# A change to a kernel

A Trainium2 kernel in raw Bass. Each change is traced through the code before it is run; then its result is given, and at the end why.

## The inputs

From the reference program:

~~~python
D_MODEL = 1024
BATCH = 1
SEQ = 512
DEPTH = 2
N_MIXERS = 2
N_GDN_LAYERS = (DEPTH + 1) // 2
N_DIFF_LAYERS = DEPTH // 2
GDN_HEADS = 8
GDN_DK = 128
GDN_DV = 128
GDN_QK = GDN_HEADS * GDN_DK
GDN_V = GDN_HEADS * GDN_DV
GDN_CONV = 4
GDN_CHUNK = 64
GDN_IN = 2 * GDN_QK + 2 * GDN_V + 2 * GDN_HEADS
DIFF_HEADS = 8
DIFF_HD = D_MODEL // (2 * DIFF_HEADS)
DIFF_IN = 3 * D_MODEL
DIFF_Q_BLOCK = 128
ROPE_THETA = 10000.0
FFN_HIDDEN = 2816
FFN_CONV = 3
DEEPNORM_ALPHA = (2.0 * DEPTH) ** 0.25
DEEPNORM_BETA = (8.0 * DEPTH) ** -0.25
LN_EPS = 1e-5
RMS_EPS = 1e-6
kernel_name = "hybrid_gdn_diffattn_convffn_deepnorm"
_drawn_inputs = setup_inputs
def setup_inputs(seed: int = 0) -> dict:
    key = jax.random.key(seed)
    ks = jax.random.split(key, 24)
    f32 = jnp.float32
    nrm = lambda k, shape, s: jax.random.normal(k, shape, f32) * s
    x = jax.random.normal(ks[0], (BATCH, SEQ, D_MODEL), f32)
    offset = jax.random.randint(ks[1], (BATCH, 1), 0, 4096, dtype=jnp.int32)
    positions = offset + jnp.arange(SEQ, dtype=jnp.int32)[None, :]
    ng, nd = N_GDN_LAYERS, N_DIFF_LAYERS
    conv_ch = 2 * GDN_QK + GDN_V
    dt = jnp.exp(jax.random.uniform(ks[2], (ng, GDN_HEADS), f32, math.log(1e-3), math.log(1e-1)))
    return {
        "x": x,
        "positions": positions,
        "gdn_w_in": nrm(ks[3], (ng, D_MODEL, GDN_IN), D_MODEL ** -0.5),
        "gdn_conv_w": nrm(ks[4], (ng, GDN_CONV, conv_ch), GDN_CONV ** -0.5),
        "gdn_a_log": jnp.log(jax.random.uniform(ks[5], (ng, GDN_HEADS), f32, 1.0, 16.0)),
        "gdn_dt_bias": dt + jnp.log(-jnp.expm1(-dt)),
        "gdn_norm_w": 1.0 + nrm(ks[6], (ng, GDN_DV), 0.02),
        "gdn_w_out": nrm(ks[7], (ng, GDN_V, D_MODEL), GDN_V ** -0.5 * DEEPNORM_BETA),
        "diff_w_in": nrm(ks[8], (nd, D_MODEL, DIFF_IN), D_MODEL ** -0.5),
        "diff_lam_q1": nrm(ks[9], (nd, DIFF_HD), 0.1),
        "diff_lam_k1": nrm(ks[10], (nd, DIFF_HD), 0.1),
        "diff_lam_q2": nrm(ks[11], (nd, DIFF_HD), 0.1),
        "diff_lam_k2": nrm(ks[12], (nd, DIFF_HD), 0.1),
        "diff_subln_w": 1.0 + nrm(ks[13], (nd, 2 * DIFF_HD), 0.02),
        "diff_w_out": nrm(ks[14], (nd, D_MODEL, D_MODEL), D_MODEL ** -0.5 * DEEPNORM_BETA),
        "ffn_w_up": nrm(ks[15], (DEPTH, D_MODEL, 2 * FFN_HIDDEN), D_MODEL ** -0.5),
        "ffn_conv_w": nrm(ks[16], (DEPTH, FFN_CONV, 2 * FFN_HIDDEN), FFN_CONV ** -0.5),
        "ffn_conv_b": nrm(ks[17], (DEPTH, 2 * FFN_HIDDEN), 0.01),
        "ffn_w_down": nrm(ks[18], (DEPTH, FFN_HIDDEN, D_MODEL), FFN_HIDDEN ** -0.5 * DEEPNORM_BETA),
        "ln_mix_g": 1.0 + nrm(ks[19], (DEPTH, D_MODEL), 0.02),
        "ln_mix_b": nrm(ks[20], (DEPTH, D_MODEL), 0.01),
        "ln_ffn_g": 1.0 + nrm(ks[21], (DEPTH, D_MODEL), 0.02),
        "ln_ffn_b": nrm(ks[22], (DEPTH, D_MODEL), 0.01),
    }
def setup_inputs(seed=0):
    import zlib
    import numpy as np
    out = dict(_drawn_inputs(seed))
    spreads = {}
    factors = {'gdn_norm_w': 24.165,
     'diff_lam_q1': 34.724,
     'diff_lam_k1': 50.096,
     'diff_lam_k2': 33.04,
     'diff_subln_w': 24.876,
     'ffn_conv_b': 8.0,
     'ln_mix_b': 3.1,
     'ln_ffn_b': 3.054,
     'diff_lam_q2': 8.0}
    for name, (base, spread) in spreads.items():
        noise = np.random.default_rng([zlib.crc32(name.encode()), seed]).standard_normal(out[name].shape)
        drawn = base * np.exp(spread * noise) if base else spread * noise
        out[name] = __import__('jax').numpy.asarray(drawn.astype(out[name].dtype))
    for name, factor in factors.items():
        out[name] = (out[name] * factor).astype(out[name].dtype)
    return out
~~~

## The kernel

This version passes the check below. Parts that the changes do not touch are left out, as marked.

~~~python
from contextlib import ExitStack
import math
import numpy as np
import concourse.bass as bass
from concourse import mybir
F32 = mybir.dt.float32
F32R = mybir.dt.float32r
I32 = mybir.dt.int32
ALU = mybir.AluOpType
ACT = mybir.ActivationFunctionType
AX = mybir.AxisListType
ds = bass.ds
P = 128
T = 512
NT = T // P
D = 1024
KT = D // P
# ... lines 18 to 20 left out
FFN = 2816
JT = FFN // P
DEPTH = 2
# ... lines 24 to 35 left out
DOWN_PARTS = [(0, 8), (8, 8), (16, 6)]
C_GDN_IN = 0
C_GDN_OUT = C_GDN_IN + 4 * HEADS
C_UP = [C_GDN_OUT + KT, 0]
# ... lines 40 to 43 left out
C_UP[1] = C_ATT_OUT + KT
# ... lines 45 to 47 left out
T_GDN_OUT = T_GDN_IN + 4 * HEADS
T_UP = [T_GDN_OUT + KT, 0]
T_DOWN = [T_UP[0] + 2 * JT, 0]
T_QK = T_DOWN[0] + KT
T_ATT_OUT = T_QK + 2 * HEADS
T_UP[1] = T_ATT_OUT + KT
T_DOWN[1] = T_UP[1] + 2 * JT
T_OUT = [T_GDN_OUT, T_DOWN[0], T_ATT_OUT, T_DOWN[1]]
BOTH = (0, 1)
def numbered(keys):
    return {k: i + 1 for i, k in enumerate(keys)}, len(keys)
# ... lines 59 to 61 left out
DVE_AT, DVE_N = numbered(["L", "T0a", "T0", "A", "Rw", "kd", "Rv"] + LV + ["S0", "S1", "S2", "o1", "og", "hi", "lo"])
ACT_AT, ACT_N = numbered(["er", "DD", "DT", "LT", "v0", "w", "v1", "v2", "v3", "sq", "ln", "rms"])
POOL_AT, POOL_N = numbered(["GU", "GL", "MB", "mD", "mDT", "qd", "TTa", "TT"])
# ... lines 65 to 68 left out
TWO_PI = 2.0 * math.pi
def two_pi_parts():
    rest, parts = TWO_PI, []
# ... lines 72 to 78 left out
def build(nc, a):
    ctx = ExitStack()
    with ctx:
        def sb(name, shape, dt=F32):
            return ctx.enter_context(nc.sbuf_tensor(name, shape, dt))
        def sem(name):
            return ctx.enter_context(nc.semaphore(name))
        xT = sb("xT", [P, KT, T])
        x_hi = sb("x_hi", [P, KT, T], F32R)
        x_lo = sb("x_lo", [P, KT, T], F32R)
        y_at = nc.sbuf_base
        yT = sb("yT", [P, KT, T])
        raw = sb("raw", [P, RAW, SLOT])
        w_hi = sb("w_hi", [P, 2, SLOT], F32R)
        w_lo = sb("w_lo", [P, 2, SLOT], F32R)
        u_hi = sb("u_hi", [P, JT, T], F32R)
        u_lo = sb("u_lo", [P, JT, T], F32R)
        scr = sb("scr", [P, 2, T])
        vec = sb("vec", [P, 5, P])
        cos = sb("cos", [P, T])
        sin = sb("sin", [P, T])
        ident = sb("ident", [P, P])
        upto = sb("upto", [P, P])
        after = sb("after", [P, P])
        level = sb("level", [P, 7, P])
        level1T = sb("level1T", [P, P])
        ones = sb("ones", [P, P])
        mean_d = sb("mean_d", [P, P])
        mean_h = sb("mean_h", [P, P])
        swap = sb("swap", [P, P])
        causal = sb("causal", [P, P])
        beta = sb("beta", [P, NT, HEADS])
        gdec = sb("gdec", [P, NT, HEADS])
        bege = sb("bege", [P, NT, HEADS])
        kdecs = sb("kdecs", [P, NT, HEADS])
        ab = sb("ab", [P, 2, NT, 2 * HEADS])
        heads_row = sb("heads_row", [P, 2, HEADS])
# ... lines 116 to 121 stand in the diff
        ul_at = uh_at + JT * T * 4
        free_at = {"x": x_hi_at, "y": y_at, "uh0": uh_at, "uh": uh_at + HEADS * T * 4, "ul": ul_at + HEADS * T * 4}
        def place(region, slot, name, shape, dt=F32):
            return nc.alloc_sbuf_tensor_at(name, shape, dt, offset=free_at[region] + slot * slot_bytes)
        x_in = place("uh0", 0, "x_in", [P, NT, D])
        rows = place("uh", 0, "rows", [P, 5, P])
# ... lines 128 to 133 left out
        sums = place("x", 0, "sums", [P, 2, T])
        sq_ln = place("x", 2, "sq_ln", [P, 2, T])
        acc_a = place("y", 0, "acc_a", [P, 2, T])
        acc_b = place("y", 2, "acc_b", [P, 2, T])
        qT, kT, vT, gT = ([place("y", 4 * e + i, f"{n}T{e}", [P, T]) for e in BOTH] for i, n in enumerate("qkvg"))
# ... lines 139 to 143 left out
        GL, GU, MB, ER, DT, DD, LT, TM, TT, RW, RV, QD = (pair(n, i) for i, n in enumerate(
            ["GL", "GU", "MB", "ER", "DT", "DD", "LT", "TM", "TT", "RW", "RV", "QD"]))
        PB, WN, KD, AT, LM = GL, GU, MB, DT, DD
# ... lines 147 to 162 left out
        bank = [ctx.enter_context(nc.psum_tensor(f"bank{i}", [P, T], F32)) for i in range(8)]
# ... lines 164 to 166 left out
        hi_ready, lo_ready, chunk_done = sem("hi_ready"), sem("lo_ready"), sem("chunk_done")
        bank_read = [sem("bank_read0"), sem("bank_read1")]
# ... lines 169 to 171 left out
        x_split = sem("x_split")
        x_hi_ready = sem("x_hi_ready")
# ... lines 174 to 178 left out
        d_pe, d_dve, d_act, d_pool = sem("d_pe"), sem("d_dve"), sem("d_act"), sem("d_pool")
        sq_ready, ln_summed = sem("sq_ready"), sem("ln_summed")
        ln_psum, ln_act, ln_dve, ln_pool = sem("ln_psum"), sem("ln_act"), sem("ln_dve"), sem("ln_pool")
        f_act, f_dve = sem("f_act"), sem("f_dve")
        v_psum, v_out = sem("v_psum"), sem("v_out")
        t_pe, t_dve, t_act, v_head = sem("t_pe"), sem("t_dve"), sem("t_act"), sem("v_head")
        rot_pe, rope_pool, rope_head = sem("rot_pe"), sem("rope_pool"), sem("rope_head")
        n_sq, n_sum, n_std, n_dve = sem("n_sq"), sem("n_sum"), sem("n_std"), sem("n_dve")
        def wait_read(eng, r, half_t):
            eng.wait_ge(bank_read[r % 2], half_t + 2)
# ... lines 189 to 203 left out
        bias_ln = eps[:, 1:2]
# ... lines 205 to 209 left out
        def split_hi(act, base, it, r):
# ... lines 211 to 213 left out
            nc.scalar.activation(w_hi[:, r % 2, :], raw[:, r % RAW, :], ACT.Copy).then_inc(hi_ready, 1)
# ... lines 215 to 218 left out
        def products(out, r, k0, n, total, rhs_hi, rhs_lo):
            hi = w_hi[:, r % 2, :].rearrange("p (k m) -> p k m", m=P)
            lo = w_lo[:, r % 2, :].rearrange("p (k m) -> p k m", m=P)
            for k in range(n):
                kk = k0 + k
# ... lines 224 to 229 left out
        def _(sp):
            def load(base, it, r, src, first=False):
                if not first:
                    sp.wait_ge(lo_ready, base + RAW * it + r - 3)
                nk, nn = src.shape[1], src.shape[2]
# ... lines 235 to 247 left out
            def load_down(l):
                with sp.Fori(0, 2) as it:
                    for r in range(12):
                        k0, n = DOWN_PARTS[r % 3]
# ... lines 252 to 279 left out
        def _(pool):
# ... lines 281 to 305 left out
            def made(ins):
                m[0] += 1
                ins.then_inc(masks_ready, 1)
# ... lines 309 to 337 left out
            def bc(t, h):
                return t[:, :, ds(h, 1)].to_broadcast([P, NT, P])
            def rep(mask):
                return mask.unsqueeze(1).to_broadcast([P, NT, P])
            pool.wait_ge(ab_dve, AB_DVE)
            pool.wait_ge(x_split, KT)
# ... lines 344 to 347 left out
            with pool.Fori(0, PAIRS) as it:
                for e in BOTH:
                    h = 2 * it + e
                    own = 1 + h * POOL_N
                    from_act = 1 + h * ACT_N
                    pool.wait_ge(d_dve, 1 + h * DVE_N)
# ... lines 354 to 357 left out
                    pool.wait_ge(d_pool, own + POOL_AT["MB"])
# ... lines 359 to 367 left out
                    nc.gpsimd.tensor_tensor(TT[e][:, :, :], LT[e][:, :, :], rep(level1T[:, :]),
                                            ALU.mult).then_inc(d_pool, 1)
                    pool.wait_ge(d_pool, own + POOL_AT["TTa"])
                    nc.gpsimd.tensor_tensor(TT[e][:, :, :], TT[e][:, :, :], rep(ident[:, :]),
                                            ALU.add).then_inc(d_pool, 1)
# ... lines 373 to 392 stand in the diff
                if i in (0, 2):
                    pool.wait_ge(chunk_done, C_GDN_OUT if i == 0 else C_ATT_OUT)
                else:
                    pool.wait_ge(chunk_done, C_DOWN[i // 2])
                ln_sums(i)
# ... lines 398 to 404 stand in the diff
                nc.gpsimd.tensor_tensor(rope1[kind][:, :], qk_raw[kind][:, :], cos[:, :],
                                        ALU.mult).then_inc(rope_pool, 1)
            def take_v(g):
                nc.gpsimd.tensor_copy(vh[:, :, :], v_tok[:, :, ds(g * P, P)]).then_inc(v_head, 1)
            rope_cos(0, 0)
            rope_cos(0, 1)
            take_v(0)
            with pool.Fori(0, HEADS - 1) as h:
# ... lines 413 to 419 left out
        def _(act):
            act.wait_ge(eps_ready, 1)
            for m in range(KT):
                act.wait_ge(turned, m + 1)
                nc.scalar.activation(xT[:, m, :], bank[m % 2][:, :], ACT.Copy).then_inc(x_hi_ready, 1)
                act.wait_ge(x_hi_ready, 2 * m + 1)
                nc.scalar.activation(x_hi[:, m, :], xT[:, m, :], ACT.Copy).then_inc(x_hi_ready, 1)
# ... lines 427 to 435 left out
            nc.scalar.activation(z, z, ACT.Ln, bias=ones[:, 0:1]).then_inc(ab_act, 1)
# ... lines 437 to 443 left out
            nc.scalar.activation(small[:, 2:4], small[:, 0:2], ACT.Exp).then_inc(lam_act, 1)
# ... lines 445 to 452 left out
            def silu(h, e, r):
                dst = (qT, kT, vT)[r - 1][e]
                wait_read(act, r, 2 * h + r // 2)
                nc.scalar.activation(dst[:, :], scr[:, r % 2, :], ACT.Silu).then_inc(in_act, 1)
                if r < 3:
                    act.wait_ge(in_act, 1 + IA_N * h + IA["qk"[r - 1] + " silu"])
                    nc.scalar.activation(sq_qk[r - 1][:, :], dst[:, :], ACT.Square).then_inc(in_act, 1)
            def norm_ln(h, e, i):
                act.wait_ge(in_sums, 2 * h + i + 1)
                nc.scalar.activation(sq_qk[i][:, :], X(e, i)[:, :], ACT.Ln, bias=bias_rms).then_inc(in_act, 1)
# ... lines 463 to 465 left out
            def gate(h, e):
                act.wait_ge(chunk_done, 4 * h + 1)
                nc.scalar.activation(gT[e][:, :], bank[0][:, :], ACT.Silu).then_inc(bank_read[0], 1)
            def step(h, e, more):
# ... lines 470 to 478 left out
                nc.scalar.activation(LT[e][:, :, :], v3(X(e, 0)), ACT.Copy).then_inc(d_act, 1)
# ... lines 480 to 488 left out
                nc.scalar.activation(S_V[e][:, 1, :], X(e, 1)[:, 0:P], ACT.Copy).then_inc(d_act, 1)
                pe("w")
                nc.scalar.activation(WN[e][:, :, :], v3(X(e, 0)), ACT.Copy, scale=-1.0).then_inc(d_act, 1)
                if more:
                    silu(h + 1, 1 - e, 2)
                for n in range(1, NT):
                    pe(f"v{n}")
                    nc.scalar.activation(S_V[e][:, 1, :], X(e, 1)[:, n * P:(n + 1) * P], ACT.Copy).then_inc(d_act, 1)
# ... lines 497 to 499 left out
                nc.scalar.activation(PB[e][:, :, :].rearrange("p n t -> p (n t)"), X(e, 2)[:, :],
                                     ACT.Square).then_inc(d_act, 1)
# ... lines 502 to 506 left out
                nc.scalar.activation(rms, X(e, 0)[:, :], ACT.Ln, bias=bias_rms).then_inc(d_act, 1)
# ... lines 508 to 526 left out
            with act.Fori(0, PAIRS - 1) as it:
# ... lines 528 to 531 left out
            def out_tiles(i, base, parts):
                n = len(parts)
                last = base + KT * n == CHUNKS
                def body(it):
                    for r in range(4 * n):
                        if not (last and isinstance(it, int) and it == 1 and r + 2 >= 4 * n):
                            split_hi(act, base, n * it, r + 2)
# ... lines 539 to 545 stand in the diff
                if last:
                    body(0)
                    body(1)
                else:
# ... lines 550 to 566 stand in the diff
                        s, gate = r // 2, r % 2 == 0
                        p = JT * l + 2 * it + s
                        split_hi(act, C_UP[l], it, r + 2)
                        acc = (acc_a if gate else acc_b)[:, s, :]
                        t = 2 * it + s + (0 if gate else JT)
                        act.wait_ge(chunk_done, C_UP[l] + 4 * it + r + 1)
                        nc.scalar.activation(acc, bank[r % 2][:, :], ACT.Identity, bias=fcb(l, t),
                                             scale=fcw(l, 2, t)).then_inc(f_act, 1)
                        if gate:
                            wait_read(act, 0, T_UP[l] // 2 + 2 * it + s)
                            nc.scalar.activation(acc, acc, ACT.Silu).then_inc(f_act, 1)
                        else:
                            act.wait_ge(f_dve, 1 + 4 * p + 3)
                            nc.scalar.activation(u_hi[:, ds(2 * it + s, 1), :].rearrange("p a t -> p (a t)"), acc,
                                                 ACT.Copy).then_inc(f_act, 1)
# ... lines 582 to 586 left out
            with act.Fori(0, 2) as it:
# ... lines 588 to 590 left out
                for tb in range(NT):
                    nc.scalar.activation(v_tok[:, tb, ds(it * T, T)], bank[2 + tb][:, :], ACT.Copy).then_inc(v_out, 1)
            def take(g, kind):
                act.wait_ge(chunk_done, C_QK + 2 * g + kind + 1)
                if not (isinstance(g, int) and g == 0):
                    act.wait_ge(rope_pool, 2 * g + kind - 1)
                nc.scalar.activation(qk_raw[kind][:, :], bank[kind][:, :], ACT.Copy,
                                     scale=(HD ** -0.5 if kind == 0 else 1.0)).then_inc(bank_read[kind], 1)
            def step(it, r):
                h = 2 * it + r
                more = not (isinstance(h, int) and h == HEADS - 1)
                def exps(qb):
                    W = (qb + 1) * P
                    for c in range(2):
                        act.wait_ge(t_dve, 1 + h * TD_N + TD["max", qb, c])
                        nc.scalar.activation(Eb[qb % 2][c][:, 0:W], bank[4 + 2 * (qb % 2) + c][:, 0:W], ACT.Exp,
                                             bias=att_col[:, qb % 2, 0, c:c + 1],
                                             accum_out=att_col[:, qb % 2, 1, c:c + 1]).then_inc(t_act, 1)
                def turned_p(qb):
                    W = (qb + 1) * P
                    act.wait_ge(t_pe, 1 + h * TP_N + TP["turn", qb])
                    nc.scalar.activation(PTs[qb % 2][:, 0:W], bank[2][:, 0:W], ACT.Copy).then_inc(t_act, 1)
# ... lines 613 to 625 left out
                nc.scalar.activation(att_sq[:, :], att_o[:, :], ACT.Square).then_inc(n_sq, 1)
# ... lines 627 to 629 left out
                nc.scalar.activation(att_std[:, :], bank[2][:, :], ACT.Sqrt, bias=bias_rms_small,
# ... lines 631 to 635 left out
            with act.Fori(0, PAIRS - 1) as it:
# ... lines 637 to 642 left out
            out_tiles(3, C_DOWN[1], DOWN_PARTS)
            norm(3)
        @block.vector
        def _(dve):
            nc.vector.memset(eps[:, 0:1], RMS_EPS)
            nc.vector.memset(eps[:, 2:3], RMS_EPS * SMALL * SMALL)
# ... lines 649 to 655 stand in the diff
                dve.wait_ge(x_hi_ready, 2 * m + 2)
                nc.vector.tensor_tensor(x_lo[:, m, :], xT[:, m, :], x_hi[:, m, :].bitcast(F32),
                                        ALU.subtract).then_inc(x_split, 1)
            for r in range(2):
                split_lo(dve, 0, 0, r)
# ... lines 661 to 669 left out
            row = heads_row[:, 1, :].unsqueeze(1).to_broadcast([P, NT, HEADS])
            nc.vector.tensor_tensor(a_in, a_in, row, ALU.add).then_inc(ab_dve, 1)
# ... lines 672 to 675 left out
            nc.vector.tensor_scalar(ab[:, 1, :, HEADS:], ab[:, 1, :, HEADS:], 1.0, None, ALU.add).then_inc(ab_dve, 1)
            dve.wait_ge(ab_dve, 5)
            nc.vector.reciprocal(beta[:, :, :], ab[:, 1, :, HEADS:]).then_inc(ab_dve, 1)
            dve.wait_ge(ab_act, 4)
            nc.vector.tensor_tensor(a_in, a_in, z, ALU.add).then_inc(ab_dve, 1)
            dve.wait_ge(ab_dve, 7)
            nc.vector.scalar_tensor_tensor(gdec[:, :, :], a_in, -1.0,
                                           heads_row[:, 0, :].unsqueeze(1).to_broadcast([P, NT, HEADS]),
# ... lines 684 to 686 left out
            for i in range(2):
                ins = nc.vector.tensor_tensor(lamp[:, i, :], lamv[:, 2 * i, :], lamv[:, 2 * i + 1, :], ALU.mult)
            ins.then_inc(lam_dve, 1)
            dve.wait_ge(lam_dve, 1)
            nc.vector.tensor_reduce(small[:, 0:2], lamp[:, :, :], AX.X, ALU.add).then_inc(lam_dve, 1)
            dve.wait_ge(lam_act, 1)
            nc.vector.tensor_tensor(small[:, 6:7], small[:, 3:4], small[:, 2:3], ALU.subtract).then_inc(lam_dve, 1)
            dve.wait_ge(lam_dve, 3)
            nc.vector.tensor_scalar(neg_lam, small[:, 6:7], -LAM_INIT, None, ALU.add).then_inc(lam_dve, 1)
# ... lines 696 to 701 left out
            for t, shift in ((sin, 0.0), (cos, 0.25)):
                dve.wait_ge(rope_dve, k)
                nc.vector.tensor_scalar(turns[:, :], ang[:, :], 1.0 / TWO_PI, shift, ALU.mult, ALU.add).then_inc(rope_dve, 1)
                dve.wait_ge(rope_dve, k + 1)
                nc.vector.tensor_scalar(turns[:, :], turns[:, :], ROUND, ROUND, ALU.add, ALU.subtract).then_inc(rope_dve, 1)
                src = ang
                for i, part in enumerate(two_pi_parts()):
                    dve.wait_ge(rope_dve, k + 2 + i)
                    nc.vector.scalar_tensor_tensor(t[:, :], turns[:, :], -part, src[:, :], ALU.mult,
                                                   ALU.add).then_inc(rope_dve, 1)
                    src = t
                dve.wait_ge(rope_dve, k + 6)
                nc.vector.tensor_scalar(t[:, :], t[:, :], shift * TWO_PI, 3.1415925, ALU.add, ALU.min).then_inc(rope_dve, 1)
# ... lines 715 to 717 left out
            def tap(h, r, j):
# ... lines 719 to 724 left out
                ins = nc.vector.scalar_tensor_tensor(acc[:, sh:T], bank[r % 2][:, 0:T - sh], gcw(3 - sh, i * 8 + h),
                                                     acc[:, sh:T], ALU.mult, ALU.add)
                ins.then_inc(in_dve if j < 2 else bank_read[r % 2], 1)
# ... lines 728 to 733 left out
            def step(h, e, more):
                def pe(name):
                    dve.wait_ge(d_pe, 1 + h * PE_N + PE_AT[name])
                def own(name):
                    dve.wait_ge(d_dve, D_DVE0 + h * DVE_N + DVE_AT[name])
# ... lines 739 to 765 left out
                nc.vector.tensor_tensor(AT[e][:, :, :], v3(X(e, 1)), DT[e][:, :, :], ALU.mult).then_inc(d_dve, 1)
                pe("kt")
                nc.vector.tensor_tensor(RW[e][:, :, :], v3(X(e, 2)), bc(bege), ALU.mult).then_inc(d_dve, 1)
                nc.vector.tensor_tensor(KD[e][:, :, :], v3(X(e, 2)), bc(kdecs), ALU.mult).then_inc(d_dve, 1)
                pe("vt")
                nc.vector.tensor_tensor(RV[e][:, :, :], v3(X(e, 1)), bc(beta), ALU.mult).then_inc(d_dve, 1)
# ... lines 772 to 798 left out
                for n in range(NT - 1):
                    pe(f"S{n}")
                    S, new = S_V[e][:, 0, :], X(e, 0)[:, n * P:(n + 1) * P]
                    if n == 0:
                        nc.vector.tensor_copy(S, new).then_inc(d_dve, 1)
                    else:
                        own(f"S{n - 1}")
                        nc.vector.scalar_tensor_tensor(S, S, ER[e][:, n, P - 1:P], new, ALU.mult,
                                                       ALU.add).then_inc(d_dve, 1)
# ... lines 808 to 815 left out
                nc.vector.tensor_tensor(TM[e][:, :, :], v3(X(e, 2)), LT[e][:, :, :], ALU.mult).then_inc(d_dve, 1)
                own("o1")
                nc.vector.scalar_tensor_tensor(out, out, gdn_nw, gT[e][:, :], ALU.mult, ALU.mult).then_inc(d_dve, 1)
                own("og")
                nc.vector.tensor_copy(u, out).then_inc(d_dve, 1)
                own("hi")
                nc.vector.tensor_tensor(u_lo[:, slot, :].rearrange("p a t -> p (a t)"), out, u.bitcast(F32),
                                        ALU.subtract).then_inc(d_dve, 1)
# ... lines 824 to 834 left out
            with dve.Fori(0, PAIRS - 1) as it:
# ... lines 836 to 839 left out
            def out_tiles(i, base, parts):
                n = len(parts)
                last = base + KT * n == CHUNKS
                def body(it):
                    for r in range(4 * n):
                        if not (last and isinstance(it, int) and it == 1 and r + 2 >= 4 * n):
                            split_lo(dve, base, n * it, r + 2)
                        if r % n == n - 1:
                            m = r // n
                            dve.wait_ge(chunk_done, base + 4 * n * it + r + 1)
                            slot = ds(4 * it + m, 1)
                            nc.vector.scalar_tensor_tensor(
                                yT[:, slot, :].rearrange("p a t -> p (a t)"),
                                xT[:, slot, :].rearrange("p a t -> p (a t)"), ALPHA, bank[m % 2][:, :],
                                ALU.mult, ALU.add).then_inc(bank_read[m % 2], 1)
                if last:
                    body(0)
                    body(1)
                else:
# ... lines 859 to 886 stand in the diff
                    for r in range(4):
                        s, gate = r // 2, r % 2 == 0
                        p = JT * l + 2 * it + s
                        split_lo(dve, C_UP[l], it, r + 2)
                        acc = (acc_a if gate else acc_b)[:, s, :]
                        t = 2 * it + s + (0 if gate else JT)
                        n0 = 4 * p + (0 if gate else 1)
                        dve.wait_ge(f_act, 1 + 4 * p + (1 if gate else 3))
                        nc.vector.scalar_tensor_tensor(acc[:, 1:T], bank[r % 2][:, 0:T - 1], fcw(l, 1, t),
                                                       acc[:, 1:T], ALU.mult, ALU.add).then_inc(f_dve, 1)
                        dve.wait_ge(f_dve, 1 + n0 + 1)
                        nc.vector.scalar_tensor_tensor(acc[:, 2:T], bank[r % 2][:, 0:T - 2], fcw(l, 0, t),
                                                       acc[:, 2:T], ALU.mult,
                                                       ALU.add).then_inc(bank_read[r % 2], 1)
                        if not gate:
                            wait_read(dve, 1, T_UP[l] // 2 + 2 * it + s)
                            nc.vector.tensor_tensor(acc, acc_a[:, s, :], acc, ALU.mult).then_inc(f_dve, 1)
                            dve.wait_ge(f_act, 1 + 4 * p + 4)
                            slot = ds(2 * it + s, 1)
                            nc.vector.tensor_tensor(u_lo[:, slot, :].rearrange("p a t -> p (a t)"), acc,
                                                    u_hi[:, slot, :].rearrange("p a t -> p (a t)").bitcast(F32),
                                                    ALU.subtract).then_inc(f_dve, 1)
# ... lines 909 to 913 left out
            with dve.Fori(0, 2) as it:
# ... lines 915 to 919 left out
            def rope(g, kind):
# ... lines 921 to 923 left out
                nc.vector.tensor_tensor(rope2[kind][:, :], bank[4 + kind][:, :], sin[:, :], ALU.mult).then_inc(rope_head, 1)
                dve.wait_ge(rope_head, last + RD["rope2 " + name])
                dve.wait_ge(rope_pool, 2 * g + kind + 1)
                if kind == 0:
                    for c in range(2):
                        half = slice(P // 2 * c, P // 2 * (c + 1))
                        nc.vector.tensor_tensor(qz[c][half, :], rope1[0][half, :], rope2[0][half, :],
                                                ALU.add).then_inc(rope_head, 1)
                else:
                    nc.vector.tensor_tensor(kr[:, :], rope1[1][:, :], rope2[1][:, :], ALU.add).then_inc(rope_head, 1)
            def n_own(h, name):
                dve.wait_ge(n_dve, ND_N * h + ND[name])
            def inverse(h, half):
                c = slice(half * T // 2, (half + 1) * T // 2)
                dve.wait_ge(n_std, h + 1)
                nc.vector.reciprocal(att_std[:, c], att_std[:, c]).then_inc(n_dve, 1)
# ... lines 940 to 945 left out
            def split_out(h):
# ... lines 947 to 951 left out
                nc.vector.tensor_tensor(u_lo[:, slot, :].rearrange("p a t -> p (a t)"), att_o[:, :], u.bitcast(F32),
                                        ALU.subtract).then_inc(n_dve, 1)
            def step(it, r):
# ... lines 955 to 957 left out
                def own(*key):
                    dve.wait_ge(t_dve, 1 + h * TD_N + TD[key])
# ... lines 960 to 965 left out
                def mix(qb):
                    W, col = (qb + 1) * P, att_col[:, qb % 2]
                    dve.wait_ge(t_act, 1 + h * TA_N + TA["exp", qb, 1])
                    nc.vector.reciprocal(col[:, 2, :], col[:, 1, :]).then_inc(t_dve, 1)
# ... lines 970 to 974 left out
                    nc.vector.scalar_tensor_tensor(Pm[qb % 2][:, 0:W], Eb[qb % 2][1][:, 0:W], col[:, 1, 1:2],
                                                   Eb[qb % 2][0][:, 0:W], ALU.mult, ALU.add).then_inc(t_dve, 1)
# ... lines 977 to 1030 left out
        def _(pe):
            pe.wait_ge(masks_ready, 2)
            pe.wait_ge(x_loaded, 16 * NT)
            for m in range(KT):
                if m >= 2:
                    pe.wait_ge(x_hi_ready, 2 * (m - 2) + 1)
                for i in range(NT):
                    ins = nc.tensor.transpose(bank[m % 2][:, i * P:(i + 1) * P], x_in[:, i, m * P:(m + 1) * P],
# ... lines 1039 to 1045 left out
            for i in range(NT):
                for k in range(KT):
                    ins = nc.tensor.matmul(bank[2][:, 16 * i:16 * i + 16], xT[:, k, i * P:(i + 1) * P], w_ab[:, k, :],
# ... lines 1049 to 1058 left out
            def tile(base, it4, it_tile, r, t, k0=0, n=KT, total=KT, hi=x_hi, lo=x_lo):
                pe.wait_ge(lo_ready, base + RAW * it4 + r + 1)
                if k0 == 0:
                    pe.wait_ge(bank_read[t % 2], it_tile + 1)
                products(bank[t % 2][:, :], r, k0, n, total, hi, lo)
            def block_products(b, k, rhs_hi, rhs_lo, last):
                hi, lo = (w[:, b, k * P:(k + 1) * P] for w in (w_hi, w_lo))
                out = bank[b][:, :]
                nc.tensor.matmul(out, hi, rhs_hi[:, k, :], start=(k == 0), stop=False)
                nc.tensor.matmul(out, hi, rhs_lo[:, k, :], start=False, stop=False)
                ins = nc.tensor.matmul(out, lo, rhs_hi[:, k, :], start=False, stop=last)
                if last:
                    ins.then_inc(chunk_done, 1)
# ... lines 1072 to 1088 left out
            def step(h, e, more):
# ... lines 1090 to 1102 left out
                def four(i, lhsT, rhs, turn=False):
                    for n in range(NT):
                        out = X(e, i)[:, n * P:(n + 1) * P]
                        if turn:
                            ins = nc.tensor.transpose(out, lhsT(n), ident[:, :])
                        else:
                            ins = nc.tensor.matmul(out, lhsT(n), rhs(n), start=True, stop=True)
                    ins.then_inc(d_pe, 1)
# ... lines 1111 to 1162 left out
                S, V = S_V[e][:, 0, :], S_V[e][:, 1, :]
                for n in range(NT):
                    c = slice(n * P, (n + 1) * P)
                    ins = nc.tensor.matmul(X(e, 1)[:, c], TT[e][:, n, :], RV[e][:, n, :], start=True, stop=(n == 0))
                    if n > 0:
                        dve(f"S{n - 1}")
                        ins = nc.tensor.matmul(X(e, 1)[:, c], WN[e][:, n, :], S, start=False, stop=True)
                    ins.then_inc(d_pe, 1)
# ... lines 1171 to 1195 left out
            with pe.Fori(0, PAIRS - 1) as it:
                for e in BOTH:
                    step(2 * it + e, e, True)
            step(HEADS - 2, 0, True)
            step(HEADS - 1, 1, False)
            def out_tiles(i, base, t0, parts, total, ahead=0):
                n = len(parts)
                def body(it):
# ... lines 1204 to 1230 stand in the diff
            out_tiles(1, C_DOWN[0], T_DOWN[0], DOWN_PARTS, JT)
# ... lines 1232 to 1245 stand in the diff
                            nc.tensor.matmul(out, x_hi[:, kk, tok], lo[:, k, :], start=False, stop=False)
# ... lines 1247 to 1253 stand in the diff
                    if k == 0:
                        pe.wait_ge(lo_ready, C_QK + 2 * g + kind + 1)
                        pe.wait_ge(bank_read[kind], T_QK // 2 + g + 1)
                    block_products(kind, k, x_hi, x_lo, k == KT - 1)
            def rotate(g, kind):
# ... lines 1259 to 1261 left out
            def step(it, r):
                h = 2 * it + r
                last = isinstance(h, int) and h == HEADS - 1
                def dve(*key):
                    pe.wait_ge(t_dve, 1 + h * TD_N + TD[key])
                def act(*key):
                    pe.wait_ge(t_act, 1 + h * TA_N + TA[key])
# ... lines 1269 to 1273 left out
                def scores(qb):
# ... lines 1275 to 1277 left out
                    for c in range(2):
                        b = bank[4 + 2 * (qb % 2) + c]
                        nc.tensor.matmul(b[:, 0:W], qz[c][:, qb * P:W], kr[:, 0:W], start=True, stop=False)
                        nc.tensor.matmul(b[:, qb * P:W], ident[:, :], causal[:, :], start=False,
                                         stop=True).then_inc(t_pe, 1)
                def turn(qb):
# ... lines 1284 to 1286 left out
                    for kb_ in range(qb + 1):
                        c = slice(kb_ * P, (kb_ + 1) * P)
                        ins = nc.tensor.transpose(bank[2][:, c], Pm[qb % 2][:, c], ident[:, :])
                    ins.then_inc(t_pe, 1)
                def values(qb):
                    act("PT", qb)
                    for kb_ in range(qb + 1):
                        ins = nc.tensor.matmul(bank[3][:, qb * P:(qb + 1) * P], vh[:, kb_, :],
                                               PTs[qb % 2][:, kb_ * P:(kb_ + 1) * P], start=(kb_ == 0),
                                               stop=(kb_ == qb))
                    if qb == NT - 1:
                        ins.then_inc(t_pe, 1)
                fill(0, 3)
                pe.wait_ge(rope_head, R_DVE0 + RD_N * h + RD["kr"])
# ... lines 1301 to 1320 left out
                values(3)
                fill(14, 16)
                act("PT", NT - 1)
                pe.wait_ge(n_sq, h + 1)
                nc.tensor.matmul(bank[2][:, :], mean_h[:, :], att_sq[:, :], start=True, stop=True).then_inc(n_sum, 1)
# ... lines 1326 to 1331 stand in the diff
            with pe.Fori(0, PAIRS - 1) as it:
                for r in (1, 2):
                    step(it, r)
            step(0, HEADS - 1)
            pe.wait_ge(n_dve, ND_N * HEADS)
            out_tiles(2, C_ATT_OUT, T_ATT_OUT, [(0, KT)], KT, ATT_AHEAD)
            ffn(1)
            out_tiles(3, C_DOWN[1], T_DOWN[1], DOWN_PARTS, JT)
            for i in range(NT):
                for half in range(2):
# ... lines 1342 to 1347 stand in the diff
                    ins.then_inc(turned, 1)
TA, TA_N = numbered([("exp", 0, 0), ("exp", 0, 1), ("exp", 1, 0), ("exp", 1, 1), ("PT", 0), ("exp", 2, 0), ("exp", 2, 1),
                     ("PT", 1), ("exp", 3, 0), ("exp", 3, 1), ("PT", 2), ("PT", 3)])
TD, TD_N = numbered([("max", 0, 0), ("max", 0, 1)]
                    + [k for qb in range(NT) for k in ((("max", qb + 1, 0), ("max", qb + 1, 1)) if qb + 1 < NT else ())
                       + (("rec", qb), ("nl", qb), ("e0", qb), ("Pm", qb))])
TP, TP_N = numbered([("sc", 0, 0), ("sc", 0, 1), ("sc", 1, 0), ("sc", 1, 1), ("turn", 0), ("sc", 2, 0), ("sc", 2, 1),
                     ("turn", 1), ("sc", 3, 0), ("sc", 3, 1), ("turn", 2), ("turn", 3), "pv"])
RD, RD_N = numbered(["rope2 q", "qz 0", "qz 1", "rope2 k", "kr"])
ND, ND_N = numbered(["oc", "flag", "inv 0", "inv 1", "rw", "o", "hi", "lo"])
D_DVE0 = 1 + DVE_N
R_DVE0 = 1 + RD_N
VEC_ROWS = [122, 120, 88, 88, 96]
# ... lines 1361 to 1367 stand in the diff
          "diff_w_in", "diff_lam_q1", "diff_lam_k1", "diff_lam_q2", "diff_lam_k2", "diff_subln_w", "diff_w_out",
          "ffn_w_up", "ffn_conv_w", "ffn_conv_b", "ffn_w_down", "ln_mix_g", "ln_mix_b", "ln_ffn_g", "ln_ffn_b"]
def kernel(**inputs):
    import concourse.bacc as bacc
    from concourse.bass_utils import run_bass_kernel_spmd
# ... lines 1373 to 1382 left out
~~~

## The check

Each version is built for the chip and then run in the instruction-level simulator with its race detector on. The run must end, and the outputs must be finite and agree with the reference within bounds. A version can fail by a data race, a semaphore race, a deadlock, NaN or inf, wrong values, a read of memory that it has not written, or a refusal by the build. The simulator fills memory that was never written with NaN and refuses most reads of bytes that still belong to an earlier tile. The race detector takes semaphore waits and drains, with what follows from them, as order. Queue order serves between TensorE's matmuls and transposes, except in the row-tile case below; on another engine it does not order a compute instruction's write after an earlier compute instruction's read, whatever the distance. It also counts as data races, when nothing orders them, two engines on one PSUM bank and 32-partition quadrant, reads included; two matmuls from different row tiles of one tiling mode into one bank and quadrant; and two Pool instructions in which different Q7 cores both read or both write the same 16 partitions, the cores being counted from each operand's start partition. A wait on an engine's compute instruction covers its earlier compute instructions. Most reads of SBUF or PSUM bytes last written under another tensor's name are refused, padding included.

## Change 1, to the kernel above

~~~diff
--- before.py
+++ after.py
@@ -116,6 +116,7 @@
         small = sb("small", [P, 16])
         eps = sb("eps", [P, 3])
         lamv = sb("lamv", [P, 4, HD])
+        stat = sb("stat", [P, 4, NT])
         slot_bytes = 4 * T
         x_hi_at = y_at - 2 * KT * T * 4
         uh_at = y_at + (KT * T + RAW * SLOT + 2 * SLOT * 2) * 4
@@ -373,20 +374,24 @@
             def ln_sums(i):
                 nc.gpsimd.memset(sums[:, 0, :], 0.0).then_inc(ln_summed, 1)
                 nc.gpsimd.memset(sums[:, 1, :], 0.0).then_inc(ln_summed, 1)
-                with pool.Fori(0, KT // 2) as it:
+                def add(it, r):
+                    n = SUMS_N * i + 4 * it + 2 * r
+                    wait_read(pool, r, T_OUT[i] // 2 + it)
+                    pool.wait_ge(ln_summed, n + 1)
+                    nc.gpsimd.tensor_tensor(sums[:, 0, :], sums[:, 0, :],
+                                            yT[:, ds(2 * it + r, 1), :].rearrange("p a t -> p (a t)"),
+                                            ALU.add).then_inc(ln_summed, 1)
+                    pool.wait_ge(sq_ready, KT * i + 2 * it + r + 1)
+                    pool.wait_ge(ln_summed, n + 2)
+                    nc.gpsimd.tensor_tensor(sums[:, 1, :], sums[:, 1, :], sq_ln[:, r, :],
+                                            ALU.add).then_inc(ln_summed, 1)
+                with pool.Fori(0, KT // 2 - 1) as it:
                     for r in range(2):
-                        wait_read(pool, r, T_OUT[i] // 2 + it)
-                        pool.wait_ge(ln_summed, 18 * i + 4 * it + 2 * r + 1)
-                        nc.gpsimd.tensor_tensor(sums[:, 0, :], sums[:, 0, :],
-                                                yT[:, ds(2 * it + r, 1), :].rearrange("p a t -> p (a t)"),
-                                                ALU.add).then_inc(ln_summed, 1)
-                        pool.wait_ge(sq_ready, KT * i + 2 * it + r + 1)
-                        pool.wait_ge(ln_summed, 18 * i + 4 * it + 2 * r + 2)
-                        nc.gpsimd.tensor_tensor(sums[:, 1, :], sums[:, 1, :], sq_ln[:, r, :],
-                                                ALU.add).then_inc(ln_summed, 1)
+                        add(it, r)
+                add(KT // 2 - 1, 0)
             def ln_center(i):
-                pool.wait_ge(ln_act, 3 * i + 1)
-                for m_ in range(KT // 2, KT):
+                pool.wait_ge(ln_act, 2 * (i + 1))
+                for m_ in range(2, KT):
                     nc.gpsimd.tensor_tensor(yT[:, m_, :], yT[:, m_, :], scr[:, 0, :],
                                             ALU.subtract).then_inc(ln_pool, 1)
             def ln_start(i):
@@ -398,7 +403,7 @@
                 ln_center(i)
             ln_start(0)
             ln_start(1)
-            pool.wait_ge(v_out, 1 + 8)
+            pool.wait_ge(v_out, 1 + NT + 2 * NT)
             def rope_cos(g, kind):
                 wait_read(pool, kind, T_QK // 2 + g)
                 pool.wait_ge(rope_head, R_DVE0 - RD_N + RD_N * g + (RD["qz 1"] if kind == 0 else RD["kr"]))
@@ -539,7 +544,7 @@
                         if r % n == n - 1:
                             m = r // n
                             wait_read(act, m, T_OUT[i] // 2 + 2 * it + m // 2)
-                            act.wait_ge(ln_summed, 18 * i + 8 * it + 2 * m + 1)
+                            act.wait_ge(ln_summed, SUMS_N * i + 8 * it + 2 * m + 1)
                             nc.scalar.activation(sq_ln[:, m % 2, :],
                                                  yT[:, ds(4 * it + m, 1), :].rearrange("p a t -> p (a t)"),
                                                  ACT.Square).then_inc(sq_ready, 1)
@@ -550,17 +555,18 @@
                     with act.Fori(0, 2) as it:
                         body(it)
             def norm(i):
-                act.wait_ge(ln_psum, 2 * i + 1)
-                nc.scalar.activation(scr[:, 0, :], bank[2][:, :], ACT.Copy).then_inc(ln_act, 1)
-                nc.scalar.activation(scr[:, 1, :], bank[2][:, :], ACT.Square).then_inc(ln_act, 1)
-                act.wait_ge(ln_dve, LN_DVE * i + 2)
-                nc.scalar.activation(scr[:, 1, :], scr[:, 1, :], ACT.Sqrt, bias=bias_ln).then_inc(ln_act, 1)
+                nc.scalar.activation(small[:, 8:9], eps[:, 1:2], ACT.Sqrt)
+                act.wait_ge(ln_dve, LN_N * i + LN["max"])
+                nc.scalar.activation(stat[:, 3, :], stat[:, 2, :], ACT.Sqrt, bias=bias_ln).then_inc(ln_act, 1)
+                act.wait_ge(ln_psum, 3 * i + 2)
+                nc.scalar.activation(scr[:, 0, :], bank[6][:, :], ACT.Copy).then_inc(ln_act, 1)
                 for m in range(KT):
-                    act.wait_ge(ln_dve, LN_DVE * i + 8 + m)
+                    act.wait_ge(ln_dve, LN_N * i + LN["x", m])
                     nc.scalar.activation(xT[:, m, :], yT[:, m, :], ACT.Identity, bias=ln_b(i, m),
                                          scale=ln_g(i, m)).then_inc(x_hi_ready, 1)
-                    act.wait_ge(x_hi_ready, 2 * KT * (i + 1) + 2 * m + 1)
-                    nc.scalar.activation(x_hi[:, m, :], xT[:, m, :], ACT.Copy).then_inc(x_hi_ready, 1)
+                    if i < 2 * DEPTH - 1:
+                        act.wait_ge(x_hi_ready, 2 * KT * (i + 1) + 2 * m + 1)
+                        nc.scalar.activation(x_hi[:, m, :], xT[:, m, :], ACT.Copy).then_inc(x_hi_ready, 1)
             def ffn(l):
                 with act.Fori(0, JT // 2) as it:
                     for r in range(4):
@@ -649,7 +655,7 @@
             nc.vector.memset(small[:, :], 0.0)
             for i, s in enumerate([*bank_read, in_act, in_dve, d_pe, d_dve, d_act, d_pool, f_act, f_dve, v_out,
                                    t_pe, t_dve, t_act, rope_head]):
-                start = D_DVE0 if s is d_dve else R_DVE0 if s is rope_head else 1
+                start = D_DVE0 if s is d_dve else R_DVE0 if s is rope_head else 1 + NT if s is v_out else 1
                 nc.vector.memset(scr[:, 0, i:i + 1], 0.0).then_inc(s, start)
             nc.vector.memset(eps[:, 1:2], LN_EPS).then_inc(eps_ready, 1)
             for m in range(KT):
@@ -859,28 +865,42 @@
                     with dve.Fori(0, 2) as it:
                         body(it)
             def norm(i):
-                n0 = LN_DVE * i
-                dve.wait_ge(ln_psum, 2 * i + 2)
-                dve.wait_ge(ln_act, 3 * i + 2)
-                nc.vector.tensor_tensor(scr[:, 1, :], bank[3][:, :], scr[:, 1, :], ALU.subtract).then_inc(ln_dve, 1)
-                dve.wait_ge(ln_dve, n0 + 1)
-                nc.vector.tensor_scalar(scr[:, 1, :], scr[:, 1, :], 0.0, None, ALU.max).then_inc(ln_dve, 1)
-                for m in range(KT // 2):
-                    nc.vector.tensor_tensor(yT[:, m, :], yT[:, m, :], scr[:, 0, :], ALU.subtract).then_inc(ln_dve, 1)
-                dve.wait_ge(ln_act, 3 * i + 3)
-                nc.vector.reciprocal(scr[:, 1, :], scr[:, 1, :]).then_inc(ln_dve, 1)
-                dve.wait_ge(ln_dve, n0 + 7)
+                def own(*key):
+                    dve.wait_ge(ln_dve, LN_N * i + LN[key if len(key) > 1 else key[0]])
                 def lo(m):
-                    dve.wait_ge(x_hi_ready, 2 * KT * (i + 1) + 2 * m + 2)
-                    nc.vector.tensor_tensor(x_lo[:, m, :], xT[:, m, :], x_hi[:, m, :].bitcast(F32),
-                                            ALU.subtract).then_inc(x_split, 1)
+                    if i < 2 * DEPTH - 1:
+                        dve.wait_ge(x_hi_ready, 2 * KT * (i + 1) + 2 * m + 2)
+                        nc.vector.tensor_tensor(x_lo[:, m, :], xT[:, m, :], x_hi[:, m, :].bitcast(F32),
+                                                ALU.subtract).then_inc(x_split, 1)
+                dve.wait_ge(ln_psum, 3 * i + 1)
+                nc.vector.tensor_copy(stat[:, 0:2, :].rearrange("p a n -> p (a n)"),
+                                      bank[7][:, 0:2 * NT]).then_inc(ln_dve, 1)
+                own("copy")
+                nc.vector.scalar_tensor_tensor(stat[:, 2, :], stat[:, 0, :], -1.0, stat[:, 0, :], ALU.mult,
+                                               ALU.mult).then_inc(ln_dve, 1)
+                own("m2")
+                nc.vector.tensor_tensor(stat[:, 2, :], stat[:, 2, :], stat[:, 1, :], ALU.add).then_inc(ln_dve, 1)
+                own("var")
+                nc.vector.tensor_scalar(stat[:, 2, :], stat[:, 2, :], 0.0, None, ALU.max).then_inc(ln_dve, 1)
+                dve.wait_ge(ln_act, 2 * i + 1)
+                nc.vector.reciprocal(stat[:, 3, :], stat[:, 3, :]).then_inc(ln_dve, 1)
+                own("inv")
+                nc.vector.tensor_tensor(scr[:, 1, :].rearrange("p (n t) -> p n t", n=NT),
+                                        ident[:, :].unsqueeze(1).to_broadcast([P, NT, P]),
+                                        stat[:, 3, :].unsqueeze(2).to_broadcast([P, NT, P]),
+                                        ALU.mult).then_inc(ln_dve, 1)
                 for m in range(KT):
-                    if m >= KT // 2:
-                        dve.wait_ge(ln_pool, KT // 2 * i + m - KT // 2 + 1)
-                    nc.vector.tensor_tensor(yT[:, m, :], yT[:, m, :], scr[:, 1, :], ALU.mult).then_inc(ln_dve, 1)
-                    if m >= 2:
-                        lo(m - 2)
-                lo(KT - 2)
+                    if m < 2:
+                        if m == 0:
+                            dve.wait_ge(ln_act, 2 * i + 2)
+                        nc.vector.tensor_tensor(yT[:, m, :], yT[:, m, :], scr[:, 0, :], ALU.subtract).then_inc(ln_dve, 1)
+                        own("center", m)
+                        dve.wait_ge(ln_psum, 3 * i + 3)
+                    else:
+                        dve.wait_ge(ln_pool, (KT - 2) * i + m - 1)
+                    nc.vector.tensor_tensor(yT[:, m, :], yT[:, m, :], bank[7][:, :], ALU.mult).then_inc(ln_dve, 1)
+                    if m >= 1:
+                        lo(m - 1)
                 lo(KT - 1)
             def ffn(l):
                 with dve.Fori(0, JT // 2) as it:
@@ -1204,27 +1224,44 @@
                     for r in range(4 * n):
                         k0, nk = parts[r % n]
                         m = r // n
+                        static = isinstance(it, int)
+                        if total == JT and static and it == 0 and m == 0:
+                            pe.wait_ge(f_dve, 1 + 4 * (JT * (i // 2) + k0 + nk))
                         if ahead and it == 0 and m < 2:
                             for k in range(ahead, KT):
                                 block_products(m, k, u_hi, u_lo, k == KT - 1)
                         else:
                             tile(base, n * it, t0 // 2 + 2 * it + m // 2, r, m, k0, nk, total, u_hi, u_lo)
-                if ahead:
-                    body(0)
-                    body(1)
-                else:
-                    with pe.Fori(0, 2) as it:
-                        body(it)
-                pe.wait_ge(ln_summed, 18 * (i + 1))
-                for j in range(2):
-                    nc.tensor.matmul(bank[2 + j][:, :], mean_d[:, :], sums[:, j, :], start=True,
-                                     stop=True).then_inc(ln_psum, 1)
-                pe.wait_ge(x_split, KT * (i + 2))
+                body(0)
+                body(1)
+                t = KT - 1
+                pe.wait_ge(ln_summed, SUMS_N * (i + 1))
+                nc.tensor.matmul(bank[6][:, :], mean_d[:, :], sums[:, 0, :], start=True, stop=False)
+                wait_read(pe, t, T_OUT[i] // 2 + t // 2)
+                for j, rest in enumerate((yT[:, t, :], sq_ln[:, t % 2, :])):
+                    if j == 1:
+                        pe.wait_ge(sq_ready, KT * (i + 1))
+                    for b in range(NT):
+                        c, out = slice(b * P, (b + 1) * P), bank[7][:, NT * j + b:NT * j + b + 1]
+                        nc.tensor.matmul(out, sums[:, j, c], mean_d[:, 0:1], start=True, stop=False)
+                        ins = nc.tensor.matmul(out, rest[:, c], mean_d[:, 0:1], start=False, stop=True)
+                ins.then_inc(ln_psum, 1)
+                nc.tensor.matmul(bank[6][:, :], mean_d[:, :], yT[:, t, :], start=False, stop=True).then_inc(ln_psum, 1)
+                pe.wait_ge(ln_dve, LN_N * i + LN["diag"])
+                nc.tensor.matmul(bank[7][:, :], ones[:, :], scr[:, 1, :], start=True, stop=True).then_inc(ln_psum, 1)
             def ffn(l):
-                with pe.Fori(0, JT // 2) as it:
-                    for r in range(4):
+                for k in range(KT):
+                    pe.wait_ge(x_split, KT * (2 * l + 2) + k + 1)
+                    for b in range(2):
+                        if k == 0:
+                            pe.wait_ge(lo_ready, C_UP[l] + b + 1)
+                            pe.wait_ge(bank_read[b], T_UP[l] // 2 + 1)
+                        block_products(b, k, x_hi, x_lo, k == KT - 1)
+                for r in (2, 3):
+                    tile(C_UP[l], 0, T_UP[l] // 2 + r // 2, r, r)
+                with pe.Fori(0, JT // 2 - 1) as it:
+                    for r in range(4, 8):
                         tile(C_UP[l], it, T_UP[l] // 2 + 2 * it + r // 2, r, r)
-                pe.wait_ge(f_dve, 1 + 4 * JT * (l + 1))
             pe.wait_ge(d_dve, D_DVE0 + HEADS * DVE_N)
             out_tiles(0, C_GDN_OUT, T_GDN_OUT, [(0, KT)], KT, GDN_AHEAD)
             ffn(0)
@@ -1232,14 +1269,14 @@
             with pe.Fori(0, 2) as it:
                 for r in range(4):
                     pe.wait_ge(lo_ready, C_V + 4 * it + r + 1)
-                    if r == 0:
-                        pe.wait_ge(ln_act, 3 * 2)
-                        pe.wait_ge(v_out, 4 * it + 1)
                     hi = w_hi[:, r % 2, :].rearrange("p (k n) -> p k n", k=2)
                     lo = w_lo[:, r % 2, :].rearrange("p (k n) -> p k n", k=2)
                     for k in range(2):
                         kk = 2 * r + k
+                        pe.wait_ge(x_split, KT * 3 + kk + 1)
                         for tb in range(NT):
+                            if kk == 0:
+                                pe.wait_ge(v_out, NT * it + tb + 2)
                             tok = slice(tb * P, (tb + 1) * P)
                             out = bank[2 + tb][:, :]
                             nc.tensor.matmul(out, x_hi[:, kk, tok], hi[:, k, :], start=(kk == 0), stop=False)
@@ -1247,7 +1284,6 @@
                             ins = nc.tensor.matmul(out, x_lo[:, kk, tok], hi[:, k, :], start=False,
                                                    stop=(kk == KT - 1))
                     ins.then_inc(chunk_done, 1)
-            pe.wait_ge(v_out, 1 + 8)
             def project_qk(g, p0, p1):
                 for p in range(p0, p1):
                     kind, k = p // KT, p % KT
@@ -1326,6 +1362,7 @@
                 if not last:
                     rotate(h + 1, 1)
             project_qk(0, 0, 2 * KT)
+            pe.wait_ge(v_out, 1 + NT + 2 * NT)
             rotate(0, 0)
             rotate(0, 1)
             step(0, 0)
@@ -1342,6 +1379,8 @@
                     j = 2 * i + half
                     if j >= 2:
                         pe.wait_ge(turned_out, j - 1)
+                    if i == 0:
+                        pe.wait_ge(x_hi_ready, 2 * KT * 4 + 4 * (half + 1))
                     for m in range(4):
                         ins = nc.tensor.transpose(bank[j % 2][:, m * P:(m + 1) * P],
                                                   xT[:, 4 * half + m, i * P:(i + 1) * P], ident[:, :])
@@ -1361,7 +1400,9 @@
 N_PARAMS = 1 + DEPTH * 8 + 2 + 4 + 2 + 1 + 1 + 4
 N_MASKS = 2 + 1 + 2 + 2 + 2 + 1 + 3 * 7 + 2 + 2 + 3
 AB_DVE = 9
-LN_DVE = 2 + KT // 2 + 1 + KT
+SUMS_N = 2 + 2 * (KT - 1)
+LN, LN_N = numbered(["copy", "m2", "var", "max", "inv", "diag", ("center", 0), ("x", 0), ("center", 1), ("x", 1)]
+                    + [("x", m) for m in range(2, KT)])
 ROPE_DVE = 18
 LAM_DVE = 5
 INPUTS = ["x", "positions", "gdn_w_in", "gdn_conv_w", "gdn_a_log", "gdn_dt_bias", "gdn_norm_w", "gdn_w_out",
~~~

### Trace

1. The diff, in order.
   - `stat` [P,4,NT]: new SBUF tensor, 64 bytes per partition.
   - Pool `ln_sums`: adds tiles 0..6 only, on `sums`, `sq_ln`, `ln_summed`. `ln_center` takes yT tiles 2..7 and waits `ln_act` 2(i+1).
   - Pool wait on `v_out`: 9 becomes 13. The `v_out` start value goes from 1 to 5.
   - ACT `out_tiles`: 18 becomes `SUMS_N`. ACT `norm`: dummy Sqrt into `small[:, 8:9]`, Sqrt on `stat`, copy of bank 6; no `x_hi` for i = 3.
   - DVE `norm`: statistics from bank 7, a diagonal into scr 1, centring of tiles 0 and 1, multiply by bank 7, `lo` guarded by i < 3.
   - PE `out_tiles`: per-part `f_dve` waits, unrolled body, statistics in banks 6 and 7; the `x_split` wait is removed.
   - PE `ffn`: the first two chunks go k by k with `x_split` waits, and the loop is shifted by one iteration.
   - PE V: `x_split` and per-bank `v_out` waits; the `ln_act` wait is dropped. The later `v_out` wait moves behind `project_qk`.
   - Final transposes wait `x_hi_ready`. Constants `SUMS_N`, `LN`, `LN_N`.

2. Pool sums. `SUMS_N = 2 + 2 * (KT - 1)` = 16. The memsets give 1 and 2. Tile 0 waits 1 and 2 and makes 3 and 4. Tile 3 (it 1, r 1, n = 6) waits 7 and 8. `add(KT // 2 - 1, 0)` is tile 6, n = 12: it waits 13 and 14 and makes 15 and 16. ACT's Square of tile 7 waits 8 + 6 + 1 = 15, past 14, where Pool has read tile 5 from `sq_ln` slot 1. The counts close.

3. PE statistics. `wait_read(pe, t, T_OUT[i] // 2 + t // 2)` with t = 7 asks bank_read[1] for half + 5. The start value is 1 and four odd tiles are added, so yT tile 7 is written. `sq_ready` KT*(i+1) covers the last Square. Do the repeated `start=True` calls in bank 7 spoil sums? The Trainium skill's PSUM page says a first matmul clears bits, not data, over the bank. Each column's second matmul follows its first at once, so finished columns keep their data. The group open meanwhile is in bank 6, a different zero region. Closed.

4. Shapes: `sums[:, j, c]` (128×128) against `mean_d[:, 0:1]` gives one value per token on partitions, column NT*j+b. DVE copies 8 columns, all written, after ln_psum 3i+1. PE meanwhile writes only bank 6. The diagonal has stat[p,3,n] at token n*128+p, and `ones` sums it onto every partition. PE rewrites bank 7 only after `LN["diag"]` = 6.

5. DVE counts: copy 1, m2 2, var 3, max 4, inv 5, diag 6, center0 7, x0 8, center1 9, x1 10, x2..x7 11..16. The issue order is the same. The multiply of tile 2 waits ln_pool 6i+1, tile 7 waits 6i+6; Pool makes six. ACT's `ln_act` is 2i+1 then 2i+2. ACT writes stat 3 after max, and DVE reads it after 2i+1. Does norm 0 finish? ACT scales tile m after x m, copies x_hi, and DVE subtracts into x_lo: nothing here waits on a later PE product. Norm 0 completes.

6. The dummy Sqrt writes `small[:, 8:9]`. The `small` memset precedes the DVE instruction that raises `eps_ready`, which ACT waited on. The names of the small columns are partly left out, so other users of column 8 are not shown.

7. PE `ffn`, first trip, l = 0, k = 0: `pe.wait_ge(x_split, KT * (2 * l + 2) + k + 1)` asks for 8*2 + 0 + 1 = 17. Who raises `x_split`? The initial DVE loop does, once per m over KT: 8. That `pool.wait_ge(x_split, KT)` waits for the initial split agrees. Then norm 0's `lo` raises it: `lo(m - 1)` for m = 1..7 gives tiles 0..6, and `lo(KT - 1)` gives tile 7, so 8 more. The value is 16 after norm 0, and 17 is never met before norm 1.

8. Could left-out lines raise `x_split` by another 8? The removed line `pe.wait_ge(x_split, KT * (i + 2))` asked for 16 after norm 0. It was the printed guard for PE reading norm 0's x_lo. With 8 extra increments it would have been met before norm 0 began, and the old ffn would have read x_lo without order. That version passes, so the base is 8. The semaphore start list does not name `x_split` either. The parallel counter agrees: norm i waits `x_hi_ready` at 2*KT*(i+1)+2m+1, two per tile after an initial 16. Tile k of norm i is therefore ready at KT*(i+1)+k+1, which for i = 2l is 9..16 at l = 0, not 17..24.

9. Can norm 1 proceed without PE and supply 17? DVE's norm 1 needs ln_psum 4, made by PE after `ffn(0)`. Before that, DVE's ffn needs f_act 2, which ACT makes after `chunk_done` C_UP[0]+1; the first `block_products` with k = 7 would make it. PE stands at k = 0. The cycle is: PE waits for DVE's norm 1 split, DVE waits for ACT, ACT waits for PE's chunk. Pool waits on `chunk_done` C_DOWN[0]. All stop.

10. The same offset elsewhere: V waits `KT * 3 + kk + 1` = 25 at kk = 0, while norm 1 brings the value to 24. ffn(1) waits 33, while norm 2 ends at 32. Each would stop too, but the run never gets there.

11. Remaining places. The shifted ffn loop: it = 0, r = 4 waits lo_ready base+5 and bank_read T_UP/2+3, matching the third tile of that bank (start value 1, two read). At it = 9, r = 7 it waits base+44, and there are 44 chunks. The down waits are 1 + 4*(JT*l + 8, 16, 22); DVE makes four increments per unit from 1, so both u_hi and u_lo are ready.

12. `v_out` starts at 5; V waits 2..5 at it 0, met at once, and 6..9 at it 1, one per copied bank. The end is 13, as waited by Pool and PE. Final transposes: 64 after three norms, then one increment per tile, waits 68 and 72. These close.

13. Weighing: the statistics, counts and bank moves hold where printed. The `x_split` threshold in `ffn(0)` is one norm too high, and every engine that could raise it depends on PE passing that wait. It is met on every schedule, before V or ffn(1). The forecast is a hang at PE's first wait in `ffn(0)`.

Verdict before the run: it deadlocks (chance of passing: 3 in 100).

### Result

The version deadlocked.

~~~text
DeadlockException: Deadlock detected!
simulate(): machine quiescent with 9 timeline(s) still parked — deadlock:
  Core 0: DVE waits for ACT, ACT waits for PE, PE waits for DVE.
  The program has branches, so an instruction said to be still to come may never run.
  Core 0: DVE is stuck at I-3935 (TensorTensor, kernel.py:218): hi_ready (Sem104) is 42 and must be >= 43. ACT I-1931 (Activation, kernel.py:215) would add 1, but ACT is stuck at it; 57 more instructions would add to it.
  Core 0: ACT is stuck at I-1931 (Activation, kernel.py:215): chunk_done (Sem106) is 40 and must be >= 41. PE I-6773 (Matmult, kernel.py:1089) would add 1, but comes 46 instructions after I-6719, where PE is stuck; 83 more instructions would add to it.
  Core 0: PE is stuck at I-6719 (EventSemaphore, just before kernel.py:1087): x_split (Sem116) is 16 and must be >= 17. DVE I-4193 (TensorTensor, kernel.py:873) would add 1, but comes 91 instructions after I-3935, where DVE is stuck; 15 more instructions would add to it.
  Core 0: SP is stuck at I-9339 (FusedRegOps, just before kernel.py:237): lo_ready (Sem105) is 42 and must be >= 43. DVE I-3935 (TensorTensor, kernel.py:218) would add 1, but DVE is stuck at it; 57 more instructions would add to it.
  Core 0: PL is stuck at I-1030 (Memset, kernel.py:375): chunk_done (S
~~~

## Trying a fix

Step 7 found it: the message's PE, with x_split 16 and needing 17, stands at `ffn(0)`, k = 0. Step 9's cycle matches: ACT lacks chunk_done 41, DVE lacks hi_ready 43. The SP and cut Pool lines follow. Step 10 names the same slip in V and `ffn(1)`.

~~~diff
--- before.py
+++ after.py
@@ -1252,5 +1252,5 @@
             def ffn(l):
                 for k in range(KT):
-                    pe.wait_ge(x_split, KT * (2 * l + 2) + k + 1)
+                    pe.wait_ge(x_split, KT * (2 * l + 1) + k + 1)
                     for b in range(2):
                         if k == 0:
@@ -1274,5 +1274,5 @@
                     for k in range(2):
                         kk = 2 * r + k
-                        pe.wait_ge(x_split, KT * 3 + kk + 1)
+                        pe.wait_ge(x_split, KT * 2 + kk + 1)
                         for tb in range(NT):
                             if kk == 0:
~~~

Norm i brings tile k to KT*(i+1)+k+1, so the waits become 9..16, 17..24 and 25..32, each naming the tile read. PE still cannot read a tile before its x_lo is written. The risk is a fault behind the hang: earlier starts on banks 2 to 5 in V, or another user of small column 8 in left-out lines. The printed counts close, so passing is likely. Chance of passing: 85 in 100.

The patched version passed the check.

The run confirms that the patched program ends without a race and with right values in the simulator; it was not run on a chip. The patch cures the fault and gives up nothing of the change: every new `x_split` wait still goes tile by tile. V and `ffn(1)` needed the same mend and have it. No run tested either hunk alone; by the printed counts each alone would still hang, the first at V's wait for 25, the second at the wait for 17 in `ffn(0)`.

## Why change 1 failed

The rule comes from the code: a wait hangs when its count cannot be reached without an increment that itself depends on that wait being passed. Before the change, PE's removed wait `pe.wait_ge(x_split, KT * (i + 2))` asked for the count at which norm i ends, so PE met it without having to run further, and it ordered PE's reads of norm i's `x_lo` after their writes.

A chip would hang too (not run): the code's counts cannot reach the threshold, and the Trainium skill's page "Debugging Trainium Hangs" lists unsatisfiable semaphore waits as a cause.

The trace in hindsight. The forecast was right, and its cause was the real one. Step 7 decided it; step 8 secured the base without the left-out lines, and the message confirms it. Step 9 gave DVE's link as `f_act` 2, a real later need; the message shows DVE held earlier, at `hi_ready`, inside the split whose body is left out. The later faults in step 10, in V and `ffn(1)`, are mended in the patched version. Step 6 left column 8 of `small` open; step 11 took `RAW` as 4 although its value is left out. The patched version keeps both places and raised no complaint.

To carry over. When one wait for a whole stage is split into per-tile waits on a running semaphore, recompute the base from the count at which the stage before ends. Where the removed wait named the stage's last increment, as `KT * (i + 2)` does here, the wait for the last tile comes out equal to it.
